# A change to a kernel

A Trainium2 kernel in Tile for eight cores. Each change is traced through the code before it is run; then its result is given, and at the end why.

## The inputs

From the reference program:

~~~python
D_MODEL = 1024
BATCH = 1
SEQ = 256
DEPTH = 2
CHUNK = 64
Q_BLOCK = 128
MEM_LEN = 256
GMLP_BLOCK = 128
A_GROUPS = 4
A_CH = 128
A_WIDTH = A_GROUPS * A_CH
B_HEADS = 4
B_HEAD_DIM = 128
B_WIDTH = B_HEADS * B_HEAD_DIM
C_HEADS = 4
C_QK_DIM = 64
C_V_DIM = 2 * C_QK_DIM
C_WIDTH = C_HEADS * C_V_DIM
D_GROUPS = 8
D_WIDTH = 512
CONV_W = 3
EVEN_IN = 2 * A_WIDTH + 3 * B_WIDTH + B_HEADS
ODD_IN = 2 * (2 * C_HEADS * C_QK_DIM) + C_WIDTH + 3 * D_WIDTH
EVEN_MIX = A_WIDTH + B_WIDTH
ODD_MIX = C_WIDTH + D_WIDTH
M_HEADS = 4
M_HEAD_DIM = D_MODEL // M_HEADS
D_FF = 2816
N_EXPERTS = 8
TOP_K = 2
D_FF_EXPERT = 3584
REL_BUCKETS = 32
REL_MAX_DIST = 128
EPS = 1e-6
N_EVEN = (DEPTH + 1) // 2
N_ODD = DEPTH // 2
kernel_name = 'hybrid_streaming_encoder_gmlp_fox_diffattn_shortconv_moe'
~~~

The reference program's inputs, by name, type and shape, before any split over the cores:

~~~text
x: bfloat16 [1, 256, 1024]
mem: bfloat16 [1, 256, 1024]
norm_mix: bfloat16 [2, 1024]
norm_mem_q: bfloat16 [2, 1024]
norm_mem_kv: bfloat16 [2, 1024]
norm_ffn: bfloat16 [2, 1024]
norm_final: bfloat16 [1024]
even_w_in: bfloat16 [1, 1024, 2564]
fox_b_f: bfloat16 [1, 4]
gmlp_v_gain: bfloat16 [1, 512]
gmlp_w_s: bfloat16 [1, 4, 128, 128]
gmlp_b_s: bfloat16 [1, 4, 128]
even_w_out: bfloat16 [1, 1024, 1024]
odd_w_in: bfloat16 [1, 1024, 3072]
diff_lambda_q1: bfloat16 [1, 64]
diff_lambda_k1: bfloat16 [1, 64]
diff_lambda_q2: bfloat16 [1, 64]
diff_lambda_k2: bfloat16 [1, 64]
diff_subln_gain: bfloat16 [1, 512]
conv_w: bfloat16 [1, 3, 512]
odd_w_out: bfloat16 [1, 1024, 1024]
rel_bias: bfloat16 [32, 4]
mem_w_q: bfloat16 [2, 1024, 1024]
mem_w_kv: bfloat16 [2, 1024, 2048]
mem_w_o: bfloat16 [2, 1024, 1024]
ffn_w_gate: bfloat16 [1, 1024, 2816]
ffn_w_up: bfloat16 [1, 1024, 2816]
ffn_w_down: bfloat16 [1, 2816, 1024]
router_w: bfloat16 [1, 1024, 8]
moe_w_gate: bfloat16 [1, 8, 1024, 3584]
moe_w_up: bfloat16 [1, 8, 1024, 3584]
moe_w_down: bfloat16 [1, 8, 3584, 1024]
~~~

## The kernel

This version passes the check below.

~~~python
import math
import ml_dtypes
import numpy as np
import concourse.bass as bass
from concourse import mybir
F32 = mybir.dt.float32
BF = mybir.dt.bfloat16
ACT = mybir.ActivationFunctionType
ALU = mybir.AluOpType
AX = mybir.AxisListType
EPS = 1e-6
NEG = -1.0e30
NWARM = 14
WINDOW = 2
LAM_INIT = 0.8 - 0.6 * math.exp(-0.3)
LNEXP = "natural_log_exp_and_others"
GELU = "gelu_apprx_tanh_and_others"
SILU = "silu_and_others"
GROUPS = [list(range(8))]
ALL8 = ("core_a", "core_b", "hbm")
QUAD = ("core_b", "hbm")
def input_shard_spec():
    return {
        "fox_b_f": (None, QUAD),
        "gmlp_v_gain": (None, QUAD),
        "gmlp_w_s": (None, QUAD, None, None),
        "gmlp_b_s": (None, QUAD, None),
        "diff_subln_gain": (None, QUAD),
        "conv_w": (None, None, QUAD),
        "rel_bias": (None, QUAD),
        "mem_w_q": (None, None, QUAD),
        "mem_w_o": (None, QUAD, None),
        "ffn_w_gate": (None, None, ALL8),
        "ffn_w_up": (None, None, ALL8),
        "ffn_w_down": (None, ALL8, None),
        "moe_w_gate": (None, ALL8, None, None),
        "moe_w_up": (None, ALL8, None, None),
        "moe_w_down": (None, ALL8, None, None),
    }
def rel_bucket_np(rel):
    n_half, max_exact = 16, 8
    ret = np.where(rel > 0, n_half, 0)
    n = np.abs(rel)
    nf = np.maximum(n, 1).astype(np.float32)
    large = max_exact + (
        np.log(nf / np.float32(max_exact)) / np.float32(math.log(128 / max_exact)) * np.float32(n_half - max_exact)
    ).astype(np.int32)
    large = np.minimum(large, n_half - 1)
    return ret + np.where(n < max_exact, n, large)
def const_tables():
    bf = ml_dtypes.bfloat16
    i = np.arange(128)
    k = np.arange(256)
    ident = np.eye(128)
    u0 = (i[:, None] <= k[None, :]).astype(np.float32)
    u1 = (128 + i[:, None] <= k[None, :]).astype(np.float32)
    iota = np.broadcast_to(1.0 + k[None, :], (128, 256))
    shared = np.concatenate([ident, u0, u1, iota], axis=1).astype(bf)
    masks = []
    for s in range(2):
        q = s * 128 + i
        causal = np.where(k[None, :] <= q[:, None], 0.0, NEG)
        chunk = np.where(k[None, :] // 64 <= q[:, None] // 64, 0.0, NEG)
        masks.append(np.concatenate([causal, chunk], axis=1))
    masks = np.concatenate(masks, axis=0).astype(bf)
    rel = np.minimum(np.arange(512) - 255, 255)
    onehot = (rel_bucket_np(rel)[None, :] == np.arange(32)[:, None]).astype(bf)
    return shared, masks, onehot
def kernel(tc, ins, outs):
    nc = tc.nc
    V, A, PE, GP, SP = nc.vector, nc.scalar, nc.tensor, nc.gpsimd, nc.sync
    pid = nc.partition_id()
    half = pid // 4
    g = pid % 4
    shared_np, masks_np, onehot_np = const_tables()
    shared_d = nc.inline_tensor(shared_np, name="c_shared")
    masks_d = nc.inline_tensor(masks_np, name="c_masks")
    onehot_d = nc.inline_tensor(onehot_np, name="c_onehot")
    scratch = nc.dram_tensor("skew", [128, 512], BF)
    pools = []
    def pool(**kw):
        p = tc.tile_pool(**kw)
        pools.append(p)
        return p.__enter__()
    cp = pool(name="const", bufs=1)
    wp = pool(name="w", bufs=19)
    fp = pool(name="fold", bufs=10)
    ap = pool(name="act", bufs=1)
    tp = pool(name="tmp", bufs=2)
    t1 = pool(name="tmp1", bufs=1)
    pa = pool(name="psa", bufs=4, space=bass.MemoryType.PSUM)
    pb = pool(name="psb", bufs=2, space=bass.MemoryType.PSUM)
    last_act = [None]
    def table(name):
        if last_act[0] is None:
            last_act[0] = A.preload_act_table_set(name)
            return
        with tc.issue_after(last_act[0].ins):
            last_act[0] = A.preload_act_table_set(name)
    def act(*args, **kw):
        if last_act[0] is None:
            last_act[0] = A.activation(*args, **kw)
        else:
            with tc.issue_after(last_act[0].ins):
                last_act[0] = A.activation(*args, **kw)
    def wslot(shape):
        return wp.tile(shape, BF, name="w", tag="w")
    def fslot(shape):
        return fp.tile(shape, BF, name="fw", tag="fw")
    def bank(shape, dt=F32):
        return pa.tile(shape, dt, name="pa", tag="pa")
    def wide(shape, dt=F32):
        return pb.tile(shape, dt, name="pb", tag="pb")
    rs_hl = cp.tile([128, 8, 512], BF, name="rs_hl")
    V.memset(rs_hl[:], 0.0)
    issued = []
    behind = mybir.DependencyInfo(mybir.DependencyClass.Sync, mybir.DependencyReason.DATA)
    def load(out, in_):
        d = SP.dma_start(out, in_)
        if windowed[0] and len(issued) >= WINDOW:
            tc.add_manual_dep(d.ins, issued[-WINDOW].ins.name, behind, reason="loads in flight")
        issued.append(d)
    windowed = [True]
    x_sb = wslot([128, 2, 1024])
    for b in range(2):
        load(x_sb[:, b, :], ins["x"][0, b * 128 : (b + 1) * 128, :])
    cst = cp.tile([128, 896], BF, name="cst")
    A.dma_start(cst[:], shared_d[:])
    ident, u0, u1, iota = cst[:, 0:128], cst[:, 128:384], cst[:, 384:640], cst[:, 640:896]
    x_own = ap.tile([32, 1024], BF, name="x_own")
    load(x_own[:], ins["x"][0, bass.ds(pid * 32, 32), :])
    stack = ap.tile([32, 128], BF, name="stack")
    A.dma_start(stack[0:16, :], ins["norm_mix"][:, :].rearrange("l (k p) -> (l k) p", p=128))
    A.dma_start(stack[16:32, :], ins["norm_mem_kv"][:, :].rearrange("l (k p) -> (l k) p", p=128))
    stack2 = ap.tile([45, 128], BF, name="stack2")
    GP.dma_start(stack2[0:16, :], ins["norm_mem_q"][:, :].rearrange("l (k p) -> (l k) p", p=128))
    GP.dma_start(stack2[40:41, :], ins["gmlp_v_gain"][:, :])
    GP.dma_start(stack2[16:32, :], ins["norm_ffn"][:, :].rearrange("l (k p) -> (l k) p", p=128))
    GP.dma_start(stack2[32:40, :], ins["norm_final"][:].rearrange("(k p) -> k p", p=128))
    GP.dma_start(stack2[41:42, :], ins["diff_subln_gain"][:, :])
    GP.dma_start(stack2[42:45, :], ins["conv_w"][0])
    msk = cp.tile([128, 512], BF, name="msk")
    load(msk[:], masks_d[bass.ds(half * 128, 128), :])
    def col_slice(w, off):
        return w.rearrange("(k p) n -> p k n", p=128)[:, :, bass.ds(off, 128)]
    ew = ins["even_w_in"][0]
    w0a, w0b, w0c = wslot([128, 8, 2, 128]), wslot([128, 8, 2, 128]), wslot([128, 8, 128])
    load(w0b[:, :, 0, :], col_slice(ew, 512 + g * 128))
    load(w0a[:, :, 0, :], col_slice(ew, g * 128))
    load(w0c[:], col_slice(ew, 1536 + g * 128))
    load(w0a[:, :, 1, :], col_slice(ew, 1024 + g * 128))
    load(w0b[:, :, 1, :], col_slice(ew, 2048 + g * 128))
    wf = cp.tile([128, 8, 4], BF, name="wf")
    A.dma_start(wf[:], ew.rearrange("(k p) n -> p k n", p=128)[:, :, 2560:2564])
    bf_b = cp.tile([128, 1], BF, name="bf_b")
    A.dma_start(bf_b[:], ins["fox_b_f"][:, :].to_broadcast([128, 1]))
    ws_sb = ap.tile([128, 128], BF, name="ws_sb")
    A.dma_start(ws_sb[:], ins["gmlp_w_s"][0, 0])
    bs_b = cp.tile([128, 128], BF, name="bs_b")
    GP.dma_start(bs_b[:], ins["gmlp_b_s"][0].to_broadcast([128, 128]))
    mem_sb = wslot([128, 2, 1024])
    load(mem_sb[:], ins["mem"][0].rearrange("(b p) d -> p b d", p=128))
    def load_rows(src_of):
        t = wslot([128, 2, 1024])
        for j in range(2):
            load(t[:, j, :], src_of(j))
        return t
    def load_out_w(w):
        return load_rows(lambda j: w[bass.ds(j * 512 + g * 128, 128), :])
    def load_xattn(l):
        wq, wk, wv = wslot([128, 8, 256]), wslot([128, 8, 256]), wslot([128, 8, 256])
        kv = ins["mem_w_kv"][l].rearrange("(k p) n -> p k n", p=128)
        for h in range(2):
            load(wk[:, 4 * h : 4 * h + 4, :], kv[:, 4 * h : 4 * h + 4, bass.ds(g * 256, 256)])
        for h in range(2):
            load(wv[:, 4 * h : 4 * h + 4, :], kv[:, 4 * h : 4 * h + 4, bass.ds(1024 + g * 256, 256)])
        q = ins["mem_w_q"][l].rearrange("(k p) n -> p k n", p=128)
        for h in range(2):
            load(wq[:, 4 * h : 4 * h + 4, :], q[:, 4 * h : 4 * h + 4, :])
        wo = load_rows(lambda j: ins["mem_w_o"][l, j * 128 : (j + 1) * 128, :])
        return wq, wk, wv, wo
    wout0 = load_out_w(ins["even_w_out"][0])
    wq0, wk0, wv0, wo0 = load_xattn(0)
    fg = ins["ffn_w_gate"][0].rearrange("(k p) n -> p k n", p=128)
    fu = ins["ffn_w_up"][0].rearrange("(k p) n -> p k n", p=128)
    fm = [(0, 128), (128, 128), (256, 96)]
    wgu = []
    for off, m in fm:
        t = wslot([128, 2, 8, m])
        load(t[:, 0], fg[:, :, off : off + m])
        load(t[:, 1], fu[:, :, off : off + m])
        wgu.append(t)
    fd = ins["ffn_w_down"][0]
    wd_a = load_rows(lambda j: fd[j * 128 : (j + 1) * 128, :])
    wd_b = wslot([96, 1024])
    load(wd_b[:], fd[256:352, :])
    ow = ins["odd_w_in"][0]
    w1a, w1b, w1c = wslot([128, 8, 4, 64]), wslot([128, 8, 2, 128]), wslot([128, 8, 2, 128])
    owr = ow.rearrange("(k p) n -> p k n", p=128)
    for j in range(4):
        load(w1a[:, :, j, :], owr[:, :, bass.ds(j * 256 + g * 64, 64)])
    load(w1b[:, :, 0, :], col_slice(ow, 1024 + g * 128))
    load(w1b[:, :, 1, :], col_slice(ow, 1536 + g * 128))
    load(w1c[:, :, 0, :], col_slice(ow, 2048 + g * 128))
    load(w1c[:, :, 1, :], col_slice(ow, 2560 + g * 128))
    wout1 = load_out_w(ins["odd_w_out"][0])
    wq1, wk1, wv1, wo1 = load_xattn(1)
    lamt = cp.tile([128, 4, 64], BF, name="lamt")
    for n, nm in enumerate(["diff_lambda_q1", "diff_lambda_k1", "diff_lambda_q2", "diff_lambda_k2"]):
        GP.dma_start(lamt[:, n, :], ins[nm][:, :].to_broadcast([128, 64]))
    oh_sb = ap.tile([32, 512], BF, name="oh_sb")
    GP.dma_start(oh_sb[:], onehot_d[:])
    rel_sb = cp.tile([32, 1], BF, name="rel_sb")
    GP.dma_start(rel_sb[:], ins["rel_bias"][:, :])
    wr = cp.tile([128, 8, 8], BF, name="wr")
    GP.dma_start(wr[:], ins["router_w"][0].rearrange("(k p) n -> p k n", p=128))
    mg = ins["moe_w_gate"][0, 0].rearrange("(k p) n -> p k n", p=128)
    mu = ins["moe_w_up"][0, 0].rearrange("(k p) n -> p k n", p=128)
    md = ins["moe_w_down"][0, 0]
    moe_tiles = {}
    def load_moe(i):
        j, w = i // 3, i % 3
        alloc = fslot if 18 <= i < 26 else wslot
        if w < 2:
            src = (mg, mu)[w]
            t = alloc([128, 8, 256])
            for h in range(2):
                load(t[:, 4 * h : 4 * h + 4, :], src[:, 4 * h : 4 * h + 4, j * 256 : (j + 1) * 256])
        else:
            t = alloc([128, 2, 1024])
            for r in range(2):
                load(t[:, r, :], md[(2 * j + r) * 128 : (2 * j + r + 1) * 128, :])
        moe_tiles[i] = t
    next_moe = [0]
    def load_moe_upto(n):
        while next_moe[0] < n:
            load_moe(next_moe[0])
            next_moe[0] += 1
    load_moe_upto(0)
    eps_t = cp.tile([128, 1], F32, name="eps_t")
    V.memset(eps_t[:], EPS)
    last_act[0] = A.preload_act_table_set(LNEXP)
    ones = cp.tile([128, 128], BF, name="ones")
    V.memset(ones[:], 1.0)
    gT = cp.tile([128, 77], F32, name="gT")
    def load_gains(src, off):
        n = src.shape[0]
        st_ps = bank([128, n], BF)
        PE.transpose(st_ps[:], src[:], ident[0:n, 0:n])
        V.tensor_copy(gT[:, off : off + n], st_ps[:])
    order = tc.manual_schedule(engines={mybir.EngineType.PE})
    order.__enter__()
    load_gains(stack, 0)
    rs_in = [rs_hl[:].rearrange("p s f -> p (s f)")[:, i * 2048 : i * 2048 + 2048].rearrange("p (s f) -> p s f", s=8) for i in range(2)]
    rs_rv = cp.tile([128, 8, 512], BF, name="rs_rv")
    ag_hl = cp.tile([128, 8, 2, 8, 32], BF, name="ag_hl")
    ag_rv = ag_hl[:].rearrange("p r i k t -> p (r i k t)")[:, 0:2048].rearrange("p (r k t) -> p r k t", r=8, k=8)
    xn_hl = cp.tile([128, 2, 8, 32], BF, name="xn_hl")
    ident32 = cp.tile([128, 128], F32, name="ident32")
    V.tensor_copy(ident32[:], ident)
    rs_rn = rs_rv[:].rearrange("p s f -> p (s f)")[:, 0:2048].rearrange("p (s f) -> p s f", s=8)
    xT = cp.tile([128, 8, 32], F32, name="xT")
    xn = cp.tile([128, 8, 32], BF, name="xn")
    def gain(i, ntok):
        return gT[:, i * 8 : i * 8 + 8].unsqueeze(2).to_broadcast([128, 8, ntok])
    def rstd_from(ssq, n, name):
        r = tp.tile(list(ssq.shape), F32, name=name + "_r")
        act(r[:], ssq, ACT.Ln, bias=eps_t[0 : ssq.shape[0]], scale=1.0 / n)
        act(r[:], r[:], ACT.Exp, scale=-0.5)
        return r
    def rows_rstd(src, name):
        ssq = tp.tile([128, 2], F32, name=name + "_ssq")
        for b in range(2):
            junk = t1.tile([128, 1024], BF, name="junk", tag="junk")
            A.activation(junk[:], src[:, b, :], ACT.Square, accum_out=ssq[:, b : b + 1])
        return rstd_from(ssq[:], 1024, name)
    def rows_to_free(r, name):
        rb = t1.tile([128, 2, 128], F32, name="rb", tag="rb")
        ps = bank([128, 256])
        for b in range(2):
            V.tensor_scalar(rb[:, b, :], ones[:], r[:, b : b + 1], None, ALU.mult)
            PE.matmul(ps[:, b * 128 : (b + 1) * 128], rb[:, b, :], ident32[:], start=True, stop=True)
        t = ap.tile([128, 256], F32, name=name)
        V.tensor_copy(t[:], ps[:])
        return t
    def transpose_gain(src, dsts, first):
        for b in range(2):
            lo_eng = V if first else GP
            ps = wide([128, 8, 128], BF)
            for k in range(8):
                PE.transpose(ps[:, k, :], src[:, b, k * 128 : (k + 1) * 128], ident)
            bs = slice(b * 128, (b + 1) * 128)
            for hi, lo, gi in dsts:
                for ks in (slice(0, 4), slice(4, 8)):
                    x32 = tp.tile([128, 4, 128], F32, name="x32", tag="x32")
                    V.tensor_tensor(x32[:], ps[:, ks, :], gain(gi, 128)[:, ks, :], ALU.mult)
                    A.copy(hi[:, ks, bs], x32[:])
                    lo_eng.tensor_tensor(lo[:, ks, bs], x32[:], hi[:, ks, bs], ALU.subtract)
    xhl = [fslot([128, 8, 256]), fslot([128, 8, 256])]
    transpose_gain(x_sb, [(xhl[0], xhl[1], 0)], True)
    warm = bank([128, 512])
    for i in range(NWARM):
        PE.matmul(warm[:], ident, cst[:, 128:640], start=True, stop=True)
    xr = rows_rstd(x_sb, "x")
    xrB = rows_to_free(xr, "xrB")
    xo_ps = bank([128, 8, 32], BF)
    for k in range(8):
        PE.transpose(xo_ps[:, k, :], x_own[:, k * 128 : (k + 1) * 128], ident[0:32, 0:32])
    V.tensor_copy(xT[:], xo_ps[:])
    def own_tokens(src, name):
        t = tp.tile([128, 8, 128], BF, name="own", tag="own")
        V.tensor_copy(t[:], src[:, :, bass.ds(half * 128, 128)])
        return t
    def own_from_ag():
        t = tp.tile([128, 8, 128], BF, name="own", tag="own")
        V.tensor_copy(
            t[:].rearrange("p k (r t) -> p r k t", r=4), ag_rv[:, bass.ds(half * 4, 4), :, :]
        )
        return t
    def softmax_rows(lg):
        nmx = tp.tile([128, 1], F32, name="nmx")
        V.tensor_reduce(nmx[:], lg, AX.X, ALU.max, negate=True)
        e = tp.tile([128, 256], F32, name="e", tag="e")
        ssum = tp.tile([128, 1], F32, name="ssum")
        act(e[:], lg, ACT.Exp, bias=nmx[:], accum_out=ssum[:])
        r = tp.tile([128, 1], F32, name="rsm")
        V.reciprocal(r[:], ssum[:])
        return e, r
    def transpose_p(p):
        ps = bank([128, 2, 128], BF)
        for b in range(2):
            PE.transpose(ps[:, b, :], p[:, b * 128 : (b + 1) * 128], ident)
        pT = tp.tile([128, 2, 128], BF, name="pT", tag="pT")
        V.tensor_copy(pT[:], ps[:])
        return pT
    def emit_partial(pairs, dst, hl=False):
        ps = wide([128, 8, 128])
        for n in range(8):
            for j, (w, y) in enumerate(pairs):
                PE.matmul(ps[:, n, :], w[:, n * 128 : (n + 1) * 128], y, start=(j == 0), stop=(j == len(pairs) - 1))
        dv = dst[:, bass.ds(half * 4, 4), :].rearrange("p s (i n t) -> p i n s t", n=8, t=32)
        src = ps[:].rearrange("p n (s t) -> p n s t", s=4)
        lo, hi = slice(0, 4), slice(4, 8)
        if hl:
            h0 = A.copy(dv[:, 0, lo], src[:, lo])
            l0 = V.tensor_tensor(dv[:, 1, lo], src[:, lo], dv[:, 0, lo], ALU.subtract)
            h1 = A.copy(dv[:, 0, hi], src[:, hi])
            tc.declare_no_dep(h1.ins, l0.ins, reason="disjoint columns")
            V.tensor_tensor(dv[:, 1, hi], src[:, hi], dv[:, 0, hi], ALU.subtract)
        else:
            a = V.tensor_copy(dv[:, 0, lo], src[:, lo])
            b = A.copy(dv[:, 0, hi], src[:, hi])
            tc.declare_no_dep(b.ins, a.ins, reason="disjoint columns")
    ccm = tc.collective(
        replica_groups=GROUPS, sems=13, shared_outs=[rs_rv[:].rearrange("p r f -> p (r f)"), ag_hl[:].rearrange("p r i k t -> p (r i k t)")]
    )
    cc = ccm.__enter__()
    sem_i = [0]
    def next_sem():
        s = cc.sems[sem_i[0]]
        sem_i[0] += 1
        return s
    def reduce_scatter(src, quad, hl=False, pieces=0):
        s = next_sem()
        rv = rs_rv[:] if hl else rs_rn
        inc = cc.remote_dma_broadcast_einops(rv, src, remote_sem=s, rearrange="R p S f -> S p R f")
        cc.wait_inc(s, inc, acquire=[rv])
        fill(pieces)
        ps = bank([128, 256])
        if quad:
            todo = [rv[:, bass.ds(half * 4 + i, 1), h * 256 : h * 256 + 256] for i in range(4) for h in range(2 if hl else 1)]
        else:
            todo = [rs_rn[:, i, :] for i in range(8)]
        for i, t in enumerate(todo):
            PE.matmul(ps[:], ident, t, start=(i == 0), stop=(i == len(todo) - 1))
        V.tensor_tensor(
            xT[:].rearrange("p k t -> p (k t)"), ps[:], xT[:].rearrange("p k t -> p (k t)"), ALU.add
        )
    def norm_own(gi, out, lo=None):
        sq = t1.tile([128, 8, 32], BF, name="sq", tag="sq")
        A.activation(sq[:], xT[:], ACT.Square)
        ps = bank([128, 32])
        for k in range(8):
            PE.matmul(ps[:], ones[:], sq[:, k, :], start=(k == 0), stop=(k == 7))
        xg = t1.tile([128, 8, 32], F32, name="xg", tag="xg")
        V.tensor_tensor(xg[:], xT[:], gain(gi, 32), ALU.mult)
        r = rstd_from(ps[:], 1024, "n")
        rb = r[:].unsqueeze(1).to_broadcast([128, 8, 32])
        if len(out.shape) == 4:
            V.tensor_tensor(
                out,
                xg[:].rearrange("p (i k) t -> p i k t", i=2),
                r[:].unsqueeze(1).unsqueeze(1).to_broadcast([128, 2, 4, 32]),
                ALU.mult,
            )
        elif lo is None:
            V.tensor_tensor(out, xg[:], rb, ALU.mult)
        else:
            V.tensor_tensor(xg[:], xg[:], rb, ALU.mult)
            V.tensor_copy(out, xg[:])
            V.tensor_tensor(lo, xg[:], out, ALU.subtract)
    def all_gather(dst=None, src=None, pieces=0):
        s = next_sem()
        dst = ag_rv.rearrange("p r k t -> p r (k t)") if dst is None else dst
        src = xn[:].rearrange("p k t -> p (k t)") if src is None else src
        inc = cc.remote_dma_broadcast_einops(dst, src, remote_sem=s, repeat="R p f -> S p R f")
        cc.wait_inc(s, inc, acquire=[dst])
        fill(pieces)
    def boundary(src, quad, gi, in_rs=0, in_ag=0):
        reduce_scatter(src, quad, pieces=in_rs)
        norm_own(gi, xn[:])
        all_gather(pieces=in_ag)
    def tok_all(k):
        return ag_rv[:, :, k, :]
    def full_from_ag():
        t = fslot([128, 8, 256])
        for b in range(2):
            V.tensor_copy(
                t[:, :, b * 128 : (b + 1) * 128].rearrange("p k (r t) -> p r k t", r=4),
                ag_rv[:, 4 * b : 4 * b + 4, :, :],
            )
        return t
    def acc_hl(out, pairs):
        n = len(pairs)
        for i, (a, b) in enumerate(pairs):
            PE.matmul(out, a, b, start=(i == 0), stop=(i == n - 1))
    folded = []
    work = [None]
    def fill(n=99):
        for _ in range(n):
            if next(work[0], 0) == 0:
                return
    mrB = []
    def mem_fold(l, wq, wk, wv, wo):
        if l == 1:
            mT.append([fslot([128, 8, 256]) for i in range(2)])
            transpose_gain(mem_sb, [(mT[1][0], mT[1][1], 3)], False)
            yield
        kf = tp.tile([128, 2, 256], F32, name="kf", tag="kf")
        kT = ap.tile([128, 2, 2, 256], BF, name="kT")
        vT = ap.tile([128, 2, 256], BF, name="vT")
        mrB2 = mrB[0][:].unsqueeze(1).to_broadcast([128, 2, 256])
        yield
        ps = bank([128, 2, 256])
        for h in range(2):
            if h:
                yield
            acc_hl(ps[:, h, :], [(wk[:, k, h * 128 : (h + 1) * 128], t[:, k, :]) for t in mT[l] for k in range(8)])
        V.tensor_tensor(kf[:], ps[:], mrB2, ALU.mult)
        A.copy(kT[:, 0], kf[:])
        V.tensor_tensor(kT[:, 1], kf[:], kT[:, 0], ALU.subtract)
        ps = bank([128, 2, 256])
        yield
        for h in range(2):
            if h:
                yield
            acc_hl(ps[:, h, :], [(wv[:, k, h * 128 : (h + 1) * 128], mT[l][0][:, k, :]) for k in range(8)])
        V.tensor_tensor(vT[:], ps[:], mrB2, ALU.mult)
        wqT = fslot([128, 2, 8, 128])
        for h in range(2):
            yield
            tps = wide([128, 8, 128], BF)
            for k in range(8):
                PE.transpose(tps[:, k, :], wq[:, k, h * 128 : (h + 1) * 128], ident)
            A.copy(wqT[:, h], tps[:])
        fa = [fslot([128, 8, 256]) for i in range(2)]
        for k2 in range(4):
            yield
            ps = bank([128, 2, 256])
            for k in range(2):
                acc_hl(ps[:, k, :], [(wqT[:, h, 2 * k2 + k, :], kT[:, i, h, :]) for h in range(2) for i in range(2)])
            ks = slice(2 * k2, 2 * k2 + 2)
            A.mul(fa[0][:, ks, :], ps[:], 1.0 / 16.0)
            V.scalar_tensor_tensor(fa[1][:, ks, :], ps[:], 1.0 / 16.0, fa[0][:, ks, :], ALU.mult, ALU.subtract)
        fb = fslot([128, 2, 1024])
        for b in range(2):
            yield
            ps = wide([128, 2, 512])
            for n in range(2):
                acc_hl(
                    ps[:, n, :],
                    [(vT[:, h, b * 128 : (b + 1) * 128], wo[:, h, n * 512 : (n + 1) * 512]) for h in range(2)],
                )
            A.copy(fb[:, b, :].rearrange("p (n f) -> p n f", n=2), ps[:])
        folded.append((fa, fb))
    def cross_attention(fold, xs):
        fa, fb = fold
        terms = [(x[:, k, :], f[:, k, :]) for x, f in zip((xs[0], xs[0], xs[-1]), (fa[0], fa[1], fa[0])) for k in range(8)]
        if len(xs) == 1:
            terms = terms[:16]
        lg = bank([128, 256])
        acc_hl(lg[:], terms)
        e, r = softmax_rows(lg[:])
        p = tp.tile([128, 256], BF, name="p", tag="p")
        V.tensor_scalar_mul(p[:], e[:], r[:])
        pT = transpose_p(p)
        emit_partial([(fb[:, b, :], pT[:, b, :]) for b in range(2)], rs_in[0])
    xo0 = [t[:, :, bass.ds(half * 128, 128)] for t in xhl]
    ro = ap.tile([128, 1], F32, name="ro")
    V.tensor_copy(ro[:], xr[:, bass.ds(half, 1)])
    table(GELU)
    uv_ps = bank([128, 2, 128])
    acc_hl(uv_ps[:, 1, :], [(t[:, k, :], w0b[:, k, 0, :]) for t in xo0 for k in range(8)])
    acc_hl(uv_ps[:, 0, :], [(w0a[:, k, 0, :], t[:, k, :]) for t in xo0 for k in range(8)])
    ug = ap.tile([128, 2, 128], F32, name="ug")
    uz = t1.tile([128, 128], F32, name="uz")
    V.tensor_tensor(uz[:], uv_ps[:, 0, :], xrB[:, bass.ds(half * 128, 128)], ALU.mult)
    act(ug[:, 1, :], uv_ps[:, 1, :], ACT.Gelu_apprx_tanh, scale=ro[:])
    act(ug[:, 0, :], uz[:], ACT.Gelu_apprx_tanh)
    table(LNEXP)
    vv_ps = bank([128, 2, 136])
    for b in range(2):
        bs = slice(b * 128, (b + 1) * 128)
        acc_hl(vv_ps[:, b, 0:128], [(t[:, k, bs], w0b[:, k, 1, :]) for t in xhl[:1] for k in range(8)])
        acc_hl(vv_ps[:, b, 128:132], [(t[:, k, bs], wf[:, k, :]) for t in xhl for k in range(8)])
    kq_ps = bank([128, 2, 256])
    acc_hl(kq_ps[:, 0, :], [(w0c[:, k, :], t[:, k, :]) for t in xhl[:1] for k in range(8)])
    acc_hl(kq_ps[:, 1, 0:128], [(w0a[:, k, 1, :], t[:, k, :]) for t in xo0[:1] for k in range(8)])
    z = tp.tile([128, 2, 1], F32, name="z")
    V.tensor_tensor(z[:], vv_ps[:, :, 128:132][:, :, bass.ds(g, 1)], xr[:].unsqueeze(2), ALU.mult)
    V.tensor_scalar(z[:], z[:], bf_b[:], None, ALU.add)
    zn = tp.tile([128, 2, 1], F32, name="zn")
    V.tensor_scalar(zn[:], z[:], -1.0, None, ALU.mult)
    za = tp.tile([128, 2, 1], F32, name="za")
    V.tensor_tensor(za[:], z[:], zn[:], ALU.max)
    ez = tp.tile([128, 2, 1], F32, name="ez")
    act(ez[:], za[:], ACT.Exp, scale=-1.0)
    lz = tp.tile([128, 2, 1], F32, name="lz")
    act(lz[:], ez[:], ACT.Ln, bias=1.0)
    nls = tp.tile([128, 2, 1], F32, name="nls")
    V.tensor_scalar(zn[:], zn[:], 0.0, None, ALU.max)
    V.tensor_tensor(nls[:], zn[:], lz[:], ALU.add)
    nhi = tp.tile([128, 2, 1], BF, name="nhi")
    V.tensor_copy(nhi[:], nls[:])
    nlo = tp.tile([128, 2, 1], F32, name="nlo")
    V.tensor_tensor(nlo[:], nls[:], nhi[:], ALU.subtract)
    lsb = ap.tile([128, 4, 128], BF, name="lsb")
    for b in range(2):
        V.tensor_scalar(lsb[:, 2 * b, :], ones[:], nhi[:, b, :], None, ALU.mult)
        V.tensor_scalar(lsb[:, 2 * b + 1, :], ones[:], nlo[:, b, :], None, ALU.mult)
    vsq = t1.tile([128, 128], F32, name="vsq")
    vss = tp.tile([128, 1], F32, name="vss")
    A.activation(vsq[:], ug[:, 1, :], ACT.Square, accum_out=vss[:])
    vr = rstd_from(vss[:], 128, "v")
    vn = t1.tile([128, 128], BF, name="vn")
    vn_op = V.tensor_scalar_mul(vn[:], ug[:, 1, :], vr[:])
    mT = [[fslot([128, 8, 256]) for i in range(2)]]
    mr = rows_rstd(mem_sb, "m")
    transpose_gain(mem_sb, [(mT[0][0], mT[0][1], 2)], False)
    load_gains(stack2, 32)
    wT_ps = bank([128, 128], BF)
    PE.transpose(wT_ps[:], ws_sb[:], ident)
    wT = ap.tile([128, 128], BF, name="wT")
    V.tensor_copy(wT[:], wT_ps[:])
    V.memset(wT[64:128, 0:64], 0.0)
    kT0 = ap.tile([128, 256], BF, name="kT0")
    V.tensor_tensor(kT0[:], kq_ps[:, 0, :], xrB[:], ALU.mult)
    vv0 = ap.tile([128, 2, 128], BF, name="vv0")
    for b in range(2):
        V.tensor_scalar(vv0[:, b, :], vv_ps[:, b, 0:128], xr[:, b : b + 1], None, ALU.mult)
    qT0 = ap.tile([128, 128], BF, name="qT0")
    V.scalar_tensor_tensor(
        qT0[:], kq_ps[:, 1, 0:128], 128.0 ** -0.5, xrB[:, bass.ds(half * 128, 128)], ALU.mult, ALU.mult
    )
    mx_ps = bank([128, 128])
    PE.matmul(mx_ps[:], vn[:], wT[:], start=True, stop=True)
    mixed = t1.tile([128, 128], F32, name="mixed")
    V.scalar_tensor_tensor(mixed[:], mx_ps[:], gT[:, 72:73], bs_b[:], ALU.mult, ALU.add)
    V.tensor_tensor(mixed[:], mixed[:], ug[:, 0, :], ALU.mult)
    yaT = ap.tile([128, 2, 128], BF, name="yaT")
    V.tensor_copy(yaT[:, 0, :], mixed[:])
    V.tensor_tensor(yaT[:, 1, :], mixed[:], yaT[:, 0, :], ALU.subtract)
    lg0 = bank([128, 256])
    PE.matmul(lg0[:], ident, msk[:, 0:256], start=True, stop=False)
    PE.matmul(lg0[:], qT0[:], kT0[:], start=False, stop=False)
    for b, u in ((0, u0), (1, u1)):
        PE.matmul(lg0[:], lsb[:, 2 * b, :], u, start=False, stop=False)
        PE.matmul(lg0[:], lsb[:, 2 * b + 1, :], u, start=False, stop=(b == 1))
    mrB.append(rows_to_free(mr, "mrB"))
    work[0] = mem_fold(0, wq0, wk0, wv0, wo0)
    e0, r0 = softmax_rows(lg0[:])
    p0 = tp.tile([128, 256], BF, name="p", tag="p")
    V.tensor_scalar_mul(p0[:], e0[:], r0[:])
    fill(2)
    pT0 = transpose_p(p0)
    yb_ps = bank([128, 128])
    for b in range(2):
        PE.matmul(yb_ps[:], vv0[:, b, :], pT0[:, b, :], start=(b == 0), stop=(b == 1))
    ybT = ap.tile([128, 128], BF, name="ybT")
    A.copy(ybT[:], yb_ps[:])
    fill(1)
    emit_partial(
        [(wout0[:, 0, :], yaT[:, 0, :]), (wout0[:, 0, :], yaT[:, 1, :]), (wout0[:, 1, :], ybT[:])], rs_hl[:], hl=True
    )
    with tc.issue_after(vn_op.ins):
        relb = cp.tile([32, 128], BF, name="relb")
        V.tensor_scalar(relb[:], ones[0:32, :], rel_sb[:], None, ALU.mult)
        tb_ps = bank([128, 512])
        PE.matmul(tb_ps[:], relb[:], oh_sb[:], start=True, stop=True)
        tb = ap.tile([128, 512], BF, name="tb")
        A.copy(tb[:], tb_ps[:])
        SP.dma_start(scratch[:], tb[:])
        bias = ap.tile([128, 256], BF, name="bias")
        flat = scratch[:].rearrange("p f -> (p f)")[0 : 128 * 511].rearrange("(p f) -> p f", f=511)
        SP.dma_start(bias[:], flat[:, bass.ds(255 - half * 128, 256)])
        lprod = t1.tile([128, 2, 64], F32, name="lprod")
        V.tensor_tensor(lprod[:], lamt[:, 0:4:2, :], lamt[:, 1:4:2, :], ALU.mult)
        lsum = tp.tile([128, 2], F32, name="lsum")
        V.tensor_reduce(lsum[:], lprod[:], AX.X, ALU.add)
        lexp = tp.tile([128, 2], F32, name="lexp")
        act(lexp[:], lsum[:], ACT.Exp)
        lam = cp.tile([128, 1], F32, name="lam")
        V.tensor_tensor(lam[:], lexp[:, 0:1], lexp[:, 1:2], ALU.subtract)
        V.tensor_scalar(lam[:], lam[:], LAM_INIT, None, ALU.add)
        gsub = cp.tile([128, 1], F32, name="gsub")
        V.tensor_scalar(gsub[:], gT[:, 73:74], 1.0 - LAM_INIT, None, ALU.mult)
    reduce_scatter(rs_hl[:], True, hl=True, pieces=6)
    norm_own(4, xn_hl[:, 0], xn_hl[:, 1])
    all_gather(ag_hl[:].rearrange("p r i k t -> p r (i k t)"), xn_hl[:].rearrange("p i k t -> p (i k t)"))
    fill()
    xs0 = []
    for i in range(2):
        t = tp.tile([128, 8, 128], BF, name="own", tag="own")
        V.tensor_copy(
            t[:].rearrange("p k (r t) -> p r k t", r=4), ag_hl[:, bass.ds(half * 4, 4), i, :, :]
        )
        xs0.append(t)
    cross_attention(folded[0], xs0)
    work[0] = mem_fold(1, wq1, wk1, wv1, wo1)
    boundary(rs_in[0], True, 6, 1, 2)
    marks = []
    def gated(ps, m, dst):
        sil = tp.tile([128, 256], F32, name="sil", tag="sil")
        act(sil[0:m], ps[0:m, 0, :], ACT.Silu)
        marks.append(V.tensor_tensor(dst, sil[0:m], ps[0:m, 1, :], ALU.mult))
    hT = ap.tile([128, 3, 256], BF, name="hT")
    table(SILU)
    for j, (off, m) in enumerate(fm):
        ps = bank([128, 2, 256])
        for i in range(2):
            for k in range(8):
                PE.matmul(ps[0:m, i, :], wgu[j][:, i, k, :], tok_all(k), start=(k == 0), stop=(k == 7))
        gated(ps, m, hT[0:m, j, :])
    table(LNEXP)
    rsv = rs_in[1].rearrange("p s (n t) -> p n s t", n=8)
    for q in range(2):
        ps = wide([128, 4, 256])
        for n in range(4):
            ns = slice((4 * q + n) * 128, (4 * q + n + 1) * 128)
            PE.matmul(ps[:, n, :], wd_a[:, 0, ns], hT[:, 0, :], start=True, stop=False)
            PE.matmul(ps[:, n, :], wd_a[:, 1, ns], hT[:, 1, :], start=False, stop=False)
            PE.matmul(ps[:, n, :], wd_b[:, ns], hT[0:96, 2, :], start=False, stop=True)
        for h in range(2):
            (V.tensor_copy, A.copy)[h](
                rsv[:, 4 * q + 2 * h : 4 * q + 2 * h + 2],
                ps[:, 2 * h : 2 * h + 2, :].rearrange("p n (s t) -> p n s t", s=8),
            )
    load_moe_upto(11)
    boundary(rs_in[1], False, 1, 1, 1)
    k1_ps = bank([128, 256])
    for k in range(8):
        PE.matmul(k1_ps[:], w1a[:, k, 2:4, :], tok_all(k), start=(k == 0), stop=(k == 7))
    kT1 = ap.tile([128, 256], BF, name="kT1")
    A.copy(kT1[:], k1_ps[:])
    xo1 = own_from_ag()
    q1_ps = bank([128, 128])
    for k in range(8):
        PE.matmul(q1_ps[:], w1a[:, k, 0:2, :], xo1[:, k, :], start=(k == 0), stop=(k == 7))
    qT1 = ap.tile([128, 128], BF, name="qT1")
    A.mul(qT1[:], q1_ps[:], 0.125)
    lgs = []
    for i in range(2):
        lg = bank([128, 256])
        PE.matmul(lg[:], ident, msk[:, 256:512], start=True, stop=False)
        PE.matmul(lg[:], ident, bias[:], start=False, stop=False)
        PE.matmul(lg[:], qT1[64 * i : 64 * i + 64, :], kT1[64 * i : 64 * i + 64, :], start=False, stop=True)
        lgs.append(lg)
    v1_ps = bank([128, 2, 128])
    xa1 = full_from_ag()
    for b in range(2):
        for k in range(8):
            PE.matmul(v1_ps[:, b, :], xa1[:, k, b * 128 : (b + 1) * 128], w1b[:, k, 0, :], start=(k == 0), stop=(k == 7))
    v1 = ap.tile([128, 2, 128], BF, name="v1")
    V.tensor_copy(v1[:], v1_ps[:])
    hg_ps = bank([128, 2, 256])
    for i, w in enumerate((w1b[:, :, 1, :], w1c[:, :, 1, :])):
        for k in range(8):
            PE.matmul(hg_ps[:, i, :], w[:, k, :], tok_all(k), start=(k == 0), stop=(k == 7))
    gb_ps = bank([128, 128])
    for k in range(8):
        PE.matmul(gb_ps[:], w1c[:, k, 0, :], xo1[:, k, :], start=(k == 0), stop=(k == 7))
    hs = t1.tile([128, 256], F32, name="hs")
    A.copy(hs[:], hg_ps[:, 0, :])
    yc = ap.tile([128, 258], F32, name="ycv")
    V.memset(yc[:, 0:2], 0.0)
    V.tensor_tensor(yc[:, 2:258], hs[:], hg_ps[:, 1, :], ALU.mult)
    yo = t1.tile([128, 130], F32, name="yo")
    V.tensor_copy(yo[:], yc[:, bass.ds(half * 128, 130)])
    c0 = t1.tile([128, 128], F32, name="c0")
    V.tensor_scalar_mul(c0[:], yo[:, 0:128], gT[:, 74:75])
    V.scalar_tensor_tensor(c0[:], yo[:, 1:129], gT[:, 75:76], c0[:], ALU.mult, ALU.add)
    V.scalar_tensor_tensor(c0[:], yo[:, 2:130], gT[:, 76:77], c0[:], ALU.mult, ALU.add)
    ydT = ap.tile([128, 128], BF, name="ydT")
    V.tensor_tensor(ydT[:], c0[:], gb_ps[:], ALU.mult)
    (e1, r1), (e2, r2) = softmax_rows(lgs[0][:]), softmax_rows(lgs[1][:])
    V.tensor_tensor(r2[:], r2[:], lam[:], ALU.mult)
    t2 = t1.tile([128, 256], F32, name="t2")
    V.tensor_scalar_mul(t2[:], e2[:], r2[:])
    pd = tp.tile([128, 256], BF, name="p", tag="p")
    V.scalar_tensor_tensor(pd[:], e1[:], r1[:], t2[:], ALU.mult, ALU.subtract)
    fill(2)
    pTd = transpose_p(pd)
    o_ps = bank([128, 128])
    for b in range(2):
        PE.matmul(o_ps[:], v1[:, b, :], pTd[:, b, :], start=(b == 0), stop=(b == 1))
    osq = t1.tile([128, 128], BF, name="osq")
    A.activation(osq[:], o_ps[:], ACT.Square)
    os_ps = bank([128, 128])
    PE.matmul(os_ps[:], ones[:], osq[:], start=True, stop=True)
    fill(1)
    orr = rstd_from(os_ps[:], 128, "o")
    ycT = ap.tile([128, 128], BF, name="ycT")
    V.scalar_tensor_tensor(ycT[:], o_ps[:], gsub[:], orr[:], ALU.mult, ALU.mult)
    emit_partial([(wout1[:, 0, :], ycT[:]), (wout1[:, 1, :], ydT[:])], rs_in[0])
    boundary(rs_in[0], True, 5, 2, 2)
    fill()
    cross_attention(folded[1], [own_from_ag()])
    load_moe_upto(18)
    boundary(rs_in[0], True, 7)
    order.__exit__(None, None, None)
    rt_ps = bank([128, 2, 8])
    ha = full_from_ag()
    for b in range(2):
        for k in range(8):
            PE.matmul(rt_ps[:, b, :], ha[:, k, b * 128 : (b + 1) * 128], wr[:, k, :], start=(k == 0), stop=(k == 7))
    htok = fslot([128, 2, 1024])
    for b in range(2):
        tps = wide([128, 1024], BF)
        for k in range(8):
            PE.transpose(tps[:, k * 128 : (k + 1) * 128], ha[:, k, b * 128 : (b + 1) * 128], ident)
        A.copy(htok[:, b, :], tps[:])
    lgt = tp.tile([128, 2, 8], F32, name="lgt")
    V.tensor_copy(lgt[:], rt_ps[:])
    top = tp.tile([128, 2, 8], F32, name="top")
    for b in range(2):
        V.max(top[:, b, :], lgt[:, b, :])
    own = tp.tile([128, 2, 1], F32, name="ownl")
    V.tensor_copy(own[:], lgt[:, :, bass.ds(pid, 1)])
    sel = tp.tile([128, 2, 1], F32, name="sel")
    V.tensor_tensor(sel[:], own[:], top[:, :, 1:2], ALU.is_ge)
    selb = tp.tile([128, 2, 1], BF, name="selb")
    V.tensor_copy(selb[:], sel[:])
    pos_ps = bank([128, 4])
    PE.matmul(pos_ps[:, 0:1], u0[:, 0:128], selb[:, 0, :], start=True, stop=True)
    PE.matmul(pos_ps[:, 1:2], u0[:, 128:256], selb[:, 0, :], start=True, stop=False)
    PE.matmul(pos_ps[:, 1:2], u1[:, 128:256], selb[:, 1, :], start=False, stop=True)
    for b in range(2):
        PE.matmul(pos_ps[:, 2:3], ones[:], selb[:, b, :], start=(b == 0), stop=(b == 1))
    pos = tp.tile([128, 2], F32, name="pos")
    V.tensor_tensor(pos[:], pos_ps[:, 0:2], sel[:].rearrange("p b o -> p (b o)"), ALU.mult)
    cnt_i = cp.tile([128, 1], mybir.dt.int32, name="cnt_i")
    V.tensor_copy(cnt_i[:], pos_ps[:, 2:3])
    dd = tp.tile([128, 2, 2], F32, name="dd")
    V.tensor_tensor(dd[:, :, 0:1], top[:, :, 1:2], top[:, :, 0:1], ALU.subtract)
    V.tensor_tensor(dd[:, :, 1:2], own[:], top[:, :, 0:1], ALU.subtract)
    ex = tp.tile([128, 2, 2], F32, name="ex")
    act(ex[:], dd[:], ACT.Exp)
    table(SILU)
    den = tp.tile([128, 2, 1], F32, name="den")
    V.tensor_scalar(den[:], ex[:, :, 0:1], 1.0, None, ALU.add)
    V.reciprocal(den[:], den[:])
    gt = tp.tile([128, 2, 1], F32, name="gt")
    V.tensor_tensor(gt[:], ex[:, :, 1:2], den[:], ALU.mult)
    ghl = tp.tile([128, 2, 2], BF, name="ghl")
    V.tensor_copy(ghl[:, :, 0:1], gt[:])
    V.tensor_tensor(ghl[:, :, 1:2], gt[:], ghl[:, :, 0:1], ALU.subtract)
    load_moe_upto(26)
    def expert_pass(base, get, first):
        S = t1.tile([128, 2, 128], BF, name="S", tag="S")
        for b in range(2):
            V.tensor_scalar(S[:, b, :], iota[:, base : base + 128], pos[:, b : b + 1], None, ALU.is_equal)
        hg = t1.tile([128, 8, 128], BF, name="hg", tag="hg")
        hps = wide([128, 8, 128])
        for k in range(8):
            for b in range(2):
                PE.matmul(hps[:, k, :], htok[:, b, k * 128 : (k + 1) * 128], S[:, b, :], start=(b == 0), stop=(b == 1))
        V.tensor_copy(hg[:, 0:4, :], hps[:, 0:4, :])
        A.copy(hg[:, 4:8, :], hps[:, 4:8, :])
        sps = bank([128, 2, 128], BF)
        gps = bank([128, 2])
        for b in range(2):
            PE.transpose(sps[:, b, :], S[:, b, :], ident)
            PE.matmul(gps[:], S[:, b, :], ghl[:, b, :], start=(b == 0), stop=(b == 1))
        ST = t1.tile([128, 2, 128], BF, name="ST", tag="ST")
        V.tensor_copy(ST[:], sps[:])
        gl = t1.tile([128, 1], F32, name="gl", tag="gl")
        V.tensor_copy(gl[:], gps[:, 0:1])
        gc = t1.tile([128, 1], F32, name="gc", tag="gc")
        V.tensor_tensor(gc[:], gps[:, 1:2], gl[:], ALU.add)
        yps = wide([128, 2, 512])
        pend = []
        def down(hm, wd, j):
            for i in range(2):
                for n in range(2):
                    PE.matmul(
                        yps[:, n, :], hm[:, i, :], wd[:, i, n * 512 : (n + 1) * 512], start=(j == 0 and i == 0), stop=(j == 13 and i == 1)
                    )
        for j in range(14):
            ps = bank([128, 2, 2, 128])
            tg, tu, td = get(3 * j), get(3 * j + 1), get(3 * j + 2)
            for i in range(2):
                for w, t in enumerate((tg, tu)):
                    acc_hl(ps[:, w, i, :], [(t[:, k, i * 128 : (i + 1) * 128], hg[:, k, :]) for k in range(8)])
            if pend:
                down(*pend.pop())
            sil = tp.tile([128, 2, 128], F32, name="sil", tag="sil")
            act(sil[:], ps[:, 0], ACT.Silu)
            hm = tp.tile([128, 2, 128], BF, name="hm", tag="hm", bufs=3)
            V.tensor_tensor(hm[:], sil[:], ps[:, 1], ALU.mult)
            pend.append((hm, td, j))
        down(*pend.pop())
        table(LNEXP)
        y = t1.tile([128, 1024], BF, name="y", tag="y")
        V.tensor_scalar(y[:, 0:512], yps[:, 0, :], gc[:], None, ALU.mult)
        A.mul(y[:, 512:1024], yps[:, 1, :], gc[:])
        for q in range(2):
            ops = wide([128, 4, 256])
            for n in range(4):
                m = 4 * q + n
                PE.matmul(ops[:, n, :], y[:, m * 128 : (m + 1) * 128], ST[:], start=True, stop=True)
            src = ops[:].rearrange("p n (s t) -> p n s t", s=8)
            dst = rsv[:, 4 * q : 4 * q + 4]
            if not first:
                V.tensor_tensor(dst, src, dst, ALU.add)
            elif q == 0:
                V.tensor_copy(dst, src)
            else:
                A.copy(dst, src)
    def prefetched(i):
        load_moe_upto(min(42, i + 26))
        return moe_tiles[i]
    expert_pass(0, prefetched, True)
    count = nc.values_load(
        cnt_i[0:1, 0:1], min_val=0, max_val=256, skip_runtime_bounds_check_because="a count of at most 256 tokens"
    )
    with tc.If(count > 128):
        def again(i):
            if i not in redo:
                load_moe(i)
                redo.add(i)
            return moe_tiles[i]
        redo = set()
        last_act[0] = None
        windowed[0] = False
        table(SILU)
        expert_pass(128, again, False)
    last_act[0] = None
    reduce_scatter(rs_in[1], False)
    xf = cp.tile([128, 4, 2, 32], BF, name="xf")
    norm_own(8, xf[:].rearrange("p k i t -> p i k t"))
    ft_ps = bank([64, 4, 128], BF)
    for k in range(4):
        PE.transpose(ft_ps[:, k, :], xf[:, k, :, :], ident)
    ft = cp.tile([64, 512], BF, name="ft")
    V.tensor_copy(ft[:].rearrange("p (k d) -> p k d", k=4), ft_ps[:])
    og = ag_hl[:].rearrange("p r i k t -> p (r i k t)")[0:64, :].rearrange("p (r f) -> p r f", r=8)
    all_gather(og, ft[:])
    ccm.__exit__(None, None, None)
    od = outs[0][0].rearrange("(r t) (i f) -> i t r f", t=32, i=2)
    for i in range(2):
        for h in range(2):
            (SP, A)[i].dma_start(od[i][:, 4 * h : 4 * h + 4, :], og[32 * i : 32 * i + 32, 4 * h : 4 * h + 4, :])
    for p in reversed(pools):
        p.__exit__(None, None, None)
~~~

## The check

Each version is built for the chip and then run in the instruction-level simulator with its race detector on. The run must end, and the outputs must be finite and agree with the reference within bounds. A version can fail by a data race, a semaphore race, a deadlock, NaN or inf, wrong values, a read of memory that it has not written, or a refusal by the build. The simulator fills memory that was never written with NaN and refuses most reads of bytes that still belong to an earlier tile. Tile gives a tile its slot at its first write; tiles of one tag take their slots in the order in which the code first writes them, while other ready work may be reordered; a deadlock over slots is found when the kernel is built.

## Change 1, to the kernel above

~~~diff
--- before.py
+++ after.py
@@ -11,7 +11,7 @@
 EPS = 1e-6
 NEG = -1.0e30
 NWARM = 14
-WINDOW = 2
+WINDOW = 3
 LAM_INIT = 0.8 - 0.6 * math.exp(-0.3)
 LNEXP = "natural_log_exp_and_others"
 GELU = "gelu_apprx_tanh_and_others"
@@ -308,21 +308,25 @@
         PE.transpose(xo_ps[:, k, :], x_own[:, k * 128 : (k + 1) * 128], ident[0:32, 0:32])
     V.tensor_copy(xT[:], xo_ps[:])
     def own_tokens(src, name):
-        t = tp.tile([128, 8, 128], BF, name="own", tag="own")
+        t = tp.tile([128, 8, 128], BF, name="own", tag="own", bufs=3)
         V.tensor_copy(t[:], src[:, :, bass.ds(half * 128, 128)])
         return t
     def own_from_ag():
-        t = tp.tile([128, 8, 128], BF, name="own", tag="own")
+        t = tp.tile([128, 8, 128], BF, name="own", tag="own", bufs=3)
         V.tensor_copy(
             t[:].rearrange("p k (r t) -> p r k t", r=4), ag_rv[:, bass.ds(half * 4, 4), :, :]
         )
         return t
-    def softmax_rows(lg):
+    def softmax_rows(lg, scale=None):
         nmx = tp.tile([128, 1], F32, name="nmx")
         V.tensor_reduce(nmx[:], lg, AX.X, ALU.max, negate=True)
         e = tp.tile([128, 256], F32, name="e", tag="e")
         ssum = tp.tile([128, 1], F32, name="ssum")
-        act(e[:], lg, ACT.Exp, bias=nmx[:], accum_out=ssum[:])
+        if scale is None:
+            act(e[:], lg, ACT.Exp, bias=nmx[:], accum_out=ssum[:])
+        else:
+            V.tensor_tensor(nmx[:], nmx[:], scale[:], ALU.mult)
+            act(e[:], lg, ACT.Exp, scale=scale[:], bias=nmx[:], accum_out=ssum[:])
         r = tp.tile([128, 1], F32, name="rsm")
         V.reciprocal(r[:], ssum[:])
         return e, r
@@ -360,12 +364,16 @@
         s = cc.sems[sem_i[0]]
         sem_i[0] += 1
         return s
-    def reduce_scatter(src, quad, hl=False, pieces=0):
+    def reduce_scatter(src, quad, hl=False, pieces=0, raw=None):
         s = next_sem()
         rv = rs_rv[:] if hl else rs_rn
         inc = cc.remote_dma_broadcast_einops(rv, src, remote_sem=s, rearrange="R p S f -> S p R f")
         cc.wait_inc(s, inc, acquire=[rv])
         fill(pieces)
+        if pieces == 0:
+            busy = bank([128, 512])
+            for i in range(7):
+                PE.matmul(busy[:], ident, cst[:, 128:640], start=True, stop=True)
         ps = bank([128, 256])
         if quad:
             todo = [rv[:, bass.ds(half * 4 + i, 1), h * 256 : h * 256 + 256] for i in range(4) for h in range(2 if hl else 1)]
@@ -373,9 +381,12 @@
             todo = [rs_rn[:, i, :] for i in range(8)]
         for i, t in enumerate(todo):
             PE.matmul(ps[:], ident, t, start=(i == 0), stop=(i == len(todo) - 1))
-        V.tensor_tensor(
-            xT[:].rearrange("p k t -> p (k t)"), ps[:], xT[:].rearrange("p k t -> p (k t)"), ALU.add
-        )
+        xflat = xT[:].rearrange("p k t -> p (k t)")
+        if raw is not None:
+            V.tensor_tensor(raw, ps[:], xflat, ALU.add)
+        V.tensor_tensor(xflat, ps[:], xflat, ALU.add)
+        if hl:
+            V.tensor_tensor(xn_hl[:, 1].rearrange("p k t -> p (k t)"), xflat, raw, ALU.subtract)
     def norm_own(gi, out, lo=None):
         sq = t1.tile([128, 8, 32], BF, name="sq", tag="sq")
         A.activation(sq[:], xT[:], ACT.Square)
@@ -415,7 +426,7 @@
     def full_from_ag():
         t = fslot([128, 8, 256])
         for b in range(2):
-            V.tensor_copy(
+            (V.tensor_copy, A.copy)[b](
                 t[:, :, b * 128 : (b + 1) * 128].rearrange("p k (r t) -> p r k t", r=4),
                 ag_rv[:, 4 * b : 4 * b + 4, :, :],
             )
@@ -469,9 +480,11 @@
             ps = bank([128, 2, 256])
             for k in range(2):
                 acc_hl(ps[:, k, :], [(wqT[:, h, 2 * k2 + k, :], kT[:, i, h, :]) for h in range(2) for i in range(2)])
-            ks = slice(2 * k2, 2 * k2 + 2)
-            A.mul(fa[0][:, ks, :], ps[:], 1.0 / 16.0)
-            V.scalar_tensor_tensor(fa[1][:, ks, :], ps[:], 1.0 / 16.0, fa[0][:, ks, :], ALU.mult, ALU.subtract)
+            for k in range(2):
+                kk = 2 * k2 + k
+                gk = gq[:, l * 8 + kk : l * 8 + kk + 1]
+                A.mul(fa[0][:, kk, :], ps[:, k, :], gk)
+                V.scalar_tensor_tensor(fa[1][:, kk, :], ps[:, k, :], gk, fa[0][:, kk, :], ALU.mult, ALU.subtract)
         fb = fslot([128, 2, 1024])
         for b in range(2):
             yield
@@ -488,9 +501,13 @@
         terms = [(x[:, k, :], f[:, k, :]) for x, f in zip((xs[0], xs[0], xs[-1]), (fa[0], fa[1], fa[0])) for k in range(8)]
         if len(xs) == 1:
             terms = terms[:16]
+        sq = tp.tile([128, 8, 128], BF, name="own", tag="own", bufs=3)
+        A.activation(sq[:], xs[0][:], ACT.Square)
         lg = bank([128, 256])
         acc_hl(lg[:], terms)
-        e, r = softmax_rows(lg[:])
+        ss = bank([128, 1])
+        acc_hl(ss[:], [(sq[:, k, :], ones[:, 0:1]) for k in range(8)])
+        e, r = softmax_rows(lg[:], rstd_from(ss[:], 1024, "q"))
         p = tp.tile([128, 256], BF, name="p", tag="p")
         V.tensor_scalar_mul(p[:], e[:], r[:])
         pT = transpose_p(p)
@@ -548,6 +565,8 @@
     mr = rows_rstd(mem_sb, "m")
     transpose_gain(mem_sb, [(mT[0][0], mT[0][1], 2)], False)
     load_gains(stack2, 32)
+    gq = cp.tile([128, 16], F32, name="gq")
+    V.tensor_scalar(gq[:], gT[:, 32:48], 1.0 / 16.0, None, ALU.mult)
     wT_ps = bank([128, 128], BF)
     PE.transpose(wT_ps[:], ws_sb[:], ident)
     wT = ap.tile([128, 128], BF, name="wT")
@@ -614,13 +633,12 @@
         V.tensor_scalar(lam[:], lam[:], LAM_INIT, None, ALU.add)
         gsub = cp.tile([128, 1], F32, name="gsub")
         V.tensor_scalar(gsub[:], gT[:, 73:74], 1.0 - LAM_INIT, None, ALU.mult)
-    reduce_scatter(rs_hl[:], True, hl=True, pieces=6)
-    norm_own(4, xn_hl[:, 0], xn_hl[:, 1])
+    reduce_scatter(rs_hl[:], True, hl=True, pieces=6, raw=xn_hl[:, 0].rearrange("p k t -> p (k t)"))
     all_gather(ag_hl[:].rearrange("p r i k t -> p r (i k t)"), xn_hl[:].rearrange("p i k t -> p (i k t)"))
     fill()
     xs0 = []
     for i in range(2):
-        t = tp.tile([128, 8, 128], BF, name="own", tag="own")
+        t = tp.tile([128, 8, 128], BF, name="own", tag="own", bufs=3)
         V.tensor_copy(
             t[:].rearrange("p k (r t) -> p r k t", r=4), ag_hl[:, bass.ds(half * 4, 4), i, :, :]
         )
@@ -722,7 +740,8 @@
     ycT = ap.tile([128, 128], BF, name="ycT")
     V.scalar_tensor_tensor(ycT[:], o_ps[:], gsub[:], orr[:], ALU.mult, ALU.mult)
     emit_partial([(wout1[:, 0, :], ycT[:]), (wout1[:, 1, :], ydT[:])], rs_in[0])
-    boundary(rs_in[0], True, 5, 2, 2)
+    reduce_scatter(rs_in[0], True, pieces=2, raw=xn[:].rearrange("p k t -> p (k t)"))
+    all_gather(pieces=2)
     fill()
     cross_attention(folded[1], [own_from_ag()])
     load_moe_upto(18)
@@ -820,22 +839,20 @@
             pend.append((hm, td, j))
         down(*pend.pop())
         table(LNEXP)
-        y = t1.tile([128, 1024], BF, name="y", tag="y")
-        V.tensor_scalar(y[:, 0:512], yps[:, 0, :], gc[:], None, ALU.mult)
-        A.mul(y[:, 512:1024], yps[:, 1, :], gc[:])
+        y = [t1.tile([128, 512], BF, name=f"y{i}", tag=f"y{i}") for i in range(2)]
+        V.tensor_scalar(y[0][:], yps[:, 0, :], gc[:], None, ALU.mult)
+        A.mul(y[1][:], yps[:, 1, :], gc[:])
         for q in range(2):
             ops = wide([128, 4, 256])
             for n in range(4):
-                m = 4 * q + n
-                PE.matmul(ops[:, n, :], y[:, m * 128 : (m + 1) * 128], ST[:], start=True, stop=True)
-            src = ops[:].rearrange("p n (s t) -> p n s t", s=8)
-            dst = rsv[:, 4 * q : 4 * q + 4]
-            if not first:
-                V.tensor_tensor(dst, src, dst, ALU.add)
-            elif q == 0:
-                V.tensor_copy(dst, src)
-            else:
-                A.copy(dst, src)
+                PE.matmul(ops[:, n, :], y[q][:, n * 128 : (n + 1) * 128], ST[:], start=True, stop=True)
+            for h in range(2):
+                src = ops[:, 2 * h : 2 * h + 2, :].rearrange("p n (s t) -> p n s t", s=8)
+                dst = rsv[:, 4 * q + 2 * h : 4 * q + 2 * h + 2]
+                if not first:
+                    V.tensor_tensor(dst, src, dst, ALU.add)
+                else:
+                    (V.tensor_copy, A.copy)[h](dst, src)
     def prefetched(i):
         load_moe_upto(min(42, i + 26))
         return moe_tiles[i]
~~~

### Trace

1. The hunks in order:
- `WINDOW` goes from 2 to 3, which loosens the load chain.
- `own` tiles in `tp` get `bufs=3`.
- `softmax_rows` gets an optional per-row `scale`.
- `reduce_scatter` gets `raw`, a `busy` PSUM tile when `pieces == 0`, and the `xn_hl[:, 1]` low part.
- `full_from_ag` does its second half on ScalarE.
- `mem_fold` multiplies by `gq` columns instead of 1/16.
- `cross_attention` adds `sq` (tag `own`), `ss` (tag `pa`) and `q_r`.
- New `gq` tile in `cp`.
- First exchange: `norm_own(4, ...)` goes, `raw=xn_hl[:, 0]` comes; `xs0` gets `bufs=3`.
- `boundary(rs_in[0], True, 5, 2, 2)` becomes `reduce_scatter` plus `all_gather` with `raw=xn`.
- `y` is split into `y0` and `y1`; the expert output copies are split by `h`.

2. Window. Is a cycle possible? `tc.add_manual_dep(d.ins, issued[-WINDOW].ins.name, ...)` always points to an earlier load. Load 0, 1, 2 are free, load 3 waits on load 0, load n on n-3. Every edge existed transitively before in a stricter form, so none is new. Each load still writes its own slice. This closes.

3. Algebra of the folded norm. Previously the query was x·r·gain, times fa/16. Now `raw` holds x, fa holds gain/16, and r is applied at the softmax. `gq = gT[:, 32:48] / 16`; `load_gains(stack2, 32)` puts `stack2` rows 0 to 15 there, which are `norm_mem_q` as `(l k)`. Layer 0, kk=0 reads column 0, kk=7 column 7; layer 1 reads columns 8 to 15. fa has the contraction dimension on its partitions, so a per-partition multiplier is the right axis. The gain indices 4 and 5 of the removed norms were columns 32 and 40, the same data.

4. Is `gq` written before use? The generator body runs first at `fill(2)`, after `gq` is bound and written in the code. `for k2 in range(4)` writes kk = 0,1 then 2,3 up to 6,7, covering all 8. `A.mul(..., gk)` has an fp32 [128,1] pointer, as `A.mul(y..., gc[:])` does. `V.scalar_tensor_tensor` has one PSUM tensor input, `ps`, and one SBUF input, so the two-PSUM-input limit of the Trainium skill's PSUM page is kept. ScalarE's k=1 read against VectorE's k=0 read of one bank would be a collision, but Tile serializes same-bank pairs of two engines within a tensor.

5. Softmax scale. `nmx` holds -max(lg). With scale r > 0, `nmx * r` is -max(r·lg), and Exp computes `exp(r·lg - r·max)`. `ss` is `sq[:, k, :]` transposed times a ones column, giving [128 tokens, 1], the partition layout of `lg`. `rstd_from(ss[:], 1024, "q")` allocates [128,1] with `eps_t[0:128]`. Ln and Exp are in the loaded LNEXP set, and Square has already been run under that set. Calls for the other softmaxes leave `scale` as None.

6. Layer 0 `raw`. `V.tensor_tensor(raw, ps[:], xflat, ALU.add)` reads the old xT, then xT is updated, then low = xT - raw. All three are [128,256]. Does a swap occur, raw from an updated xT? The xT write follows the read as a tracked WAR. Both halves of `xn_hl` are written before `all_gather` sends. In the `reduce_scatter` calls, `hl=True` occurs only where `raw` is passed. Terms are hi·fa0, hi·fa1, lo·fa0, as before.

7. Precision. `sq` comes from hi rounded to bf16 and is again rounded; over 1024 terms the rounding averages to about 1e-4 of r. The old norm also squared into bf16. Layer 1 sends one bf16 x where it formerly sent one bf16 normalised x, a similar relative error. No wrong-value mechanism appears.

8. Remote buffers. Could a peer overwrite `ag_hl` or `rs_rv` early? A peer's next reduce-scatter follows receipt of this core's gather, whose source `raw` depends on `ps`, the sum reading `rs_rv`. A peer's next gather follows this core's scatter, whose data depend on `xs0`, on `sq` through r, and on both halves of `full_from_ag` (the b=1 ScalarE half feeds `v1` and later `htok`). The number of collective calls is unchanged, so `cc.sems` of 13 still suffices.

9. Fill pieces. The removed boundary passed 2 and 2; the new calls pass 2 and 2, then `fill()`. The generator order on the manually scheduled PE is unchanged.

10. Slots of `own`. First writes: `xs0[0]`, `xs0[1]`, `sq`, then `xo1`, layer 1 query, `sq`. With three slots the first three coexist, and `xo1` reuses the slot of `xs0[0]` after the layer 0 logits. With two slots `sq` would have stalled; three closes that. All calls with the tag say `bufs=3`.

11. PSUM. `pa` 4 banks and `pb` 2 slots of 4096 bytes make 8 banks. In `cross_attention`, `lg`, `ss`, then the transpose use three `pa` slots. `busy` is [128,512] fp32, one bank, written 7 times with `start=True` and never read, like `warm`; it is met where `pieces` is 0, the boundary with gain 7 and the final scatter. Its slot is released after the last matmul, so no wait can cycle.

12. SBUF total, rounding each tile to 32 bytes. `wp` 19·4096 = 77824; `fp` 40960; `cp` 33984; `ap` 19264; `tp` 23296 (19968 in large tags, 3328 in small ones, `o_r` 1024 among them); `t1` 15456. The old sum is 210784. Growth: `own` 2048, `gq` 64, `q_r` 64; `y0` plus `y1` equal the old `y`. New sum 212960, against 208 KiB = 212992. It fits with 32 bytes spare. The skill gives that limit only approximately, so this place is thin, but the printed lines do not show an excess.

13. Expert output. For q=0 `y[0][:, n * 128 ...]`, n=0..3, covers features 0 to 511, q=1 the rest, matching the old m = 4q + n. `ops` spans two banks; h=0 takes n=0,1 (first bank), h=1 n=2,3 (second). VectorE and ScalarE so read different banks, and `dst` rows 4q+2h and the next are disjoint. The second pass adds on VectorE to rows already written.

14. Weighing. Values, orders, slots, banks and first writes all close. The riskiest new access is the third `own` slot taken by `sq`, closed by `bufs=3` on each call; its cost leaves SBUF almost full but inside the figure. A build refusal for space is the only residual doubt. The forecast is that the version passes.

Verdict before the run: it passes the check (chance of passing: 77 in 100).

### Result

The version was refused by the build.

~~~text
ValueError: Not enough space for pool "tmp1" with 15.09375 kb per partition, max_allocated=0 in MemoryType.SB. There was 14.96875 kb per partition left
Pool allocated at kernel.py:84
~~~

## Trying a fix

The pool `tmp1` (`t1`) needs 15.09375 kb, 15456 bytes, and 14.96875 kb, 15328 bytes, are left: 128 bytes too few. Step 12 counted 15456 for `t1` too, and 197504 for the other SBUF pools with the change. Together with the 15328 left these make 212832, not its 212992, so 160 bytes lie outside the printed tiles. The change added 2048 for the third `own` slot, 64 for `gq` and 64 for `q_r`; the old total of 210784 fitted. A repair must free at least 128 bytes. `kf` holds 2 x 2048 in `tp`, yet is written once per `mem_fold` and read by the next two instructions. One slot in `t1` frees 2048 bytes and keeps all three `own` slots, which the change wants.

~~~diff
--- before.py
+++ after.py
@@ -448,5 +448,5 @@
             transpose_gain(mem_sb, [(mT[1][0], mT[1][1], 3)], False)
             yield
-        kf = tp.tile([128, 2, 256], F32, name="kf", tag="kf")
+        kf = t1.tile([128, 2, 256], F32, name="kf", tag="kf")
         kT = ap.tile([128, 2, 2, 256], BF, name="kT")
         vT = ap.tile([128, 2, 256], BF, name="vT")
~~~

`tp` shrinks by 4096 bytes and `t1` grows by 2048 to 17504, against 15328 + 4096 = 19424 left, so 1920 stay spare. The second `kf` write waits only for the first one's `A.copy` and subtraction; the first generator is drained by `fill()` before the second starts, so no slot cycle arises. The remaining risk is a fault in the folded norm or the exchanges that the refusal hid, since the version never ran. Chance of passing: 84 in 100.

The patched version passed the check.

The run confirms that the patched version builds and passes; it was not run on a chip. The patch cures the fault: less space is requested. It gives up the second `kf` slot and keeps the third `own` slot. The try's "160 bytes lie outside the printed tiles" is too firm: it takes 208 KiB as exact, while the page gives it as approximate, so part or all may be a lower limit.

## Why change 1 failed

The rule is the builder's: the pools of one memory that are open at the same time, here each the sum over its tags of padded size times slots, must fit together in a partition, and the pool that no longer fits is refused. The Trainium skill's SBUF page gives the room as about 208 KiB after the DMA-descriptor scratch. Before the change the same tiles took 210784 bytes, 2048 below the 212832 that the refusal implies; that margin protected these lines.

On a chip. The build refuses this version, so no program exists and nothing reaches a chip.

The trace in hindsight. Step 12 went wrong. Its tile sums hold. The error is the other side, "against 208 KiB = 212992. It fits with 32 bytes spare". The page on SBUF writes that limit as approximate, and step 12 said so, yet a margin of 32 bytes was still closed as a fit, and step 14 repeated it. What the code showed beforehand is that the passing kernel's 210784 proves only that much, and that the change asks for 2176 bytes beyond it: 2048 for the third `own` slot and 128 for `gq` and `q_r`. By the room that the refusal implies, the third slot alone would just have fitted, and those 128 bytes are the shortage.

Step 10's "would have stalled" was not tested. With two slots `sq` could not take the slot of `xs0[0]`, since it reads that tile and the release waits for `sq` itself. The slot of `xs0[1]` is released after the logit matmuls, which do not need `sq`, so taking that one means a wait. The patched version keeps three slots and leaves the question open.

Step 2 gives a false reason in saying that every edge "existed transitively before". Load n waited on load n-2, so the old edges join only loads of equal parity, and the edge to n-3 is new. Its conclusion stands: the patched version, with the same edges to earlier loads, was built and passed.

To carry over. When a change adds tiles or slots, however small, in a kernel already near the SBUF limit, a sum within a few hundred bytes of the page's approximate 208 KiB does not show a fit. Look first for a tile whose second slot does little, as that of `kf` here.
